# A change to a kernel

A Trainium2 kernel in raw Bass. Each change is traced through the code before it is run; then its result is given, and at the end why.

## The inputs

From the reference program:

~~~python
D_MODEL = 1024
BATCH = 1
SEQ = 256
DEPTH = 2
MEM_LEN = 256
RNN_WIDTH = D_MODEL
RNN_BLOCKS = 4
RNN_BLOCK = RNN_WIDTH // RNN_BLOCKS
CONV_WIDTH = 4
LRU_C = 8.0
HEAD_DIM = 64
N_Q_HEADS = D_MODEL // HEAD_DIM
N_KV_HEADS = 2
GROUP = N_Q_HEADS // N_KV_HEADS
ATTN_WIDTH = N_Q_HEADS * HEAD_DIM
KV_WIDTH = N_KV_HEADS * HEAD_DIM
WINDOW = 128
BLOCK = 128
ROPE_THETA = 500000.0
ROT_DIM = HEAD_DIM // 4
IN_COLS = 2 * RNN_WIDTH + ATTN_WIDTH + 2 * KV_WIDTH + 2 * D_MODEL
CROSS_HEADS = 4
CROSS_HEAD_DIM = D_MODEL // CROSS_HEADS
CROSS_WIDTH = CROSS_HEADS * CROSS_HEAD_DIM
D_FF = -(-8 * D_MODEL // (3 * 256)) * 256
LN_EPS = 1e-5
DEEPNORM_ALPHA = (2 * DEPTH) ** 0.25
DEEPNORM_BETA = (8 * DEPTH) ** -0.25
NEG_INF = -1e30
DEPTH_2 = 1
GRID_W = 64
CTX_LEN = 256
MIX_W = D_MODEL
NA_HEADS = 8
NA_HEAD_DIM = 64
NA_W = NA_HEADS * NA_HEAD_DIM
NA_KH = 8
NA_KW = 16
SGU_GROUPS = 8
SGU_W = MIX_W - NA_W
SGU_GROUP_DIM = SGU_W // SGU_GROUPS
SGU_CHUNK = 128
N_GROUPS = 4
def setup_inputs(seed=0):
    out = dict(first_inputs(seed))
    for name, value in second_inputs(seed + 1).items():
        if name != "x":
            out[name + "_2"] = value
    return out
def setup_inputs(seed=0):
    import zlib
    import numpy as np
    out = dict(_drawn_inputs(seed))
    spreads = {}
    factors = {'conv_b': 6.834,
     'b_rg': 42.13,
     'b_ig': 28.933,
     'sinks': 8.0,
     'q_gain_2': 8.0,
     'k_gain_2': 8.0,
     'rpb_2': 8.0,
     'sgu_ln_2': 200.0,
     'sgu_b_2': 200.0,
     'out_gain_2': 70.4,
     'rg_b_2': 200.0,
     're_b_2': 200.0,
     'rg_w_2': 5.676,
     're_w_2': 6.408,
     'w1_2': 4.788,
     'w3_2': 4.336,
     'w2_2': 4.396}
    for name, (base, spread) in spreads.items():
        noise = np.random.default_rng([zlib.crc32(name.encode()), seed]).standard_normal(out[name].shape)
        drawn = base * np.exp(spread * noise) if base else spread * noise
        out[name] = __import__('jax').numpy.asarray(drawn.astype(out[name].dtype))
    for name, factor in factors.items():
        out[name] = (out[name] * factor).astype(out[name].dtype)
    return out
~~~

## The kernel

This version passes the check below. Parts that the changes do not touch are left out, as marked.

~~~python
from contextlib import ExitStack
import numpy as np
import concourse.bass as bass
from concourse import mybir
F = mybir.dt.float32
R = mybir.dt.float32r
ALU = mybir.AluOpType
ACT = mybir.ActivationFunctionType
AX = mybir.AxisListType
S = 256
D = 1024
DEPTH = 2
ALPHA = float((2 * DEPTH) ** 0.25)
LN_EPS = 1e-5
EPS = 1e-6
DFF = 2816
# ... lines 17 to 32 stand in the diff
                plan.append((a, e, r, 512, ((j * 256, 256), (a2, j * 256, 256))))
        def down(c):
            e, j = (l, c) if split is None else (c // split, c % split)
            plan.append((b, e, j * 256, 256, ((0, 1024),)))
        for c in range(n):
# ... lines 38 to 51 stand in the diff
        plan.append(("w_in", l, 0, 1024, ((3072, 256),)))
        plan.append(("w_rg", l, 0, 1024, ((0, 256),)))
        plan.append(("w_ig", l, 0, 1024, ((0, 256),)))
        for c in range(4):
            wide("w_in", l, 3328 + c * 512)
        for c in range(2):
            wide("w_br_rnn", l, c * 512)
        for c in range(4):
            wide("ckv_w", l, c * 512)
        for c in range(2):
# ... lines 62 to 82 stand in the diff
class Queue:
    def __init__(self, sem):
        self.sem, self.n, self.items, self.seen = sem, 0, [], {}
    def wait(self, tokens):
        for t in tokens:
            if t is None:
                continue
            if isinstance(t, list):
                self.wait(t)
                continue
            sem, value = t
            if self.seen.get(id(sem), 0) < value:
                self.seen[id(sem)] = value
                self.items.append(lambda e, sem=sem, value=value: e.wait_ge(sem, value))
    def put(self, fn, waits, inc=True):
        self.wait(waits)
        if inc:
            self.n += 1
            sem = self.sem
            self.items.append(lambda e: fn(e).then_inc(sem, 1))
            return (sem, self.n)
        self.items.append(fn)
        return None
    def last(self):
        return (self.sem, self.n)
def build(nc, ins, outs):
    ctx = ExitStack()
    with ctx:
        def sb(name, shape, dt=F):
            return ctx.enter_context(nc.sbuf_tensor(name, shape, dt))
        def sem(name):
            return ctx.enter_context(nc.semaphore(name))
        raw = sb("raw", [128, RAW, 2048])
        whs = sb("whs", [128, SPL, 2048], R)
        wls = sb("wls", [128, SPL, 2048], R)
        h = sb("h", [128, 2, D])
        P0 = [sb(f"P0{k}", [128, 8, S], R) for k in "hl"]
        P1 = [sb(f"P1{k}", [128, 8, S], R) for k in "hl"]
        memT = sb("memT", [128, 8, S])
        arena = sb("arena", [128, 6144])
        lnb = sb("lnb", [128, 2, D])
        ident = sb("ident", [128, 128])
        smask = sb("smask", [128, 256])
        rope = sb("rope", [128, 2, 2, 8])
        vec = sb("vec", [128, 2 * NVEC + 66])
        sink = sb("sink", [128, DEPTH, 16])
        sp8 = sb("sp8", [128, 2, 16])
        sm = sb("sm", [128, 704])
        mhalf = sb("mhalf", [128, 8])
        rw = sb("rw", [128, 8, 20])
        rwh = sb("rwh", [128, 8, 20], R)
# ... lines 134 to 140 stand in the diff
        tail = tail_room.enter_context(nc.sbuf_tensor("tail", [128, 16896 - 6144], F))
        banks = [ctx.enter_context(nc.psum_tensor(f"bank{i}", [128, 512], F)) for i in range(8)]
        PE, AC, VE, GP = (Queue(sem(n)) for n in ("s_pe", "s_act", "s_dve", "s_pool"))
        SP = Queue(None)
        s_raw = [sem(f"s_raw{i}") for i in range(RAW)]
        s_out = sem("s_out")
        def arr(off, *shape):
            n = 1
            for x in shape:
                n *= x
            v = tail[:, off - 6144:off - 6144 + n] if off >= 6144 else arena[:, off:off + n]
            if len(shape) == 2:
                v = v.rearrange("p (a b) -> p a b", a=shape[0])
            if len(shape) == 3:
                v = v.rearrange("p (a b c) -> p a b c", a=shape[0], b=shape[1])
            return v
        def mm(out, lhsT, rhs, start, stop, *w, inc=False, skip=False):
            return PE.put(lambda e: e.matmul(out, lhsT, rhs, start=start, stop=stop, skip_group_check=skip), w, inc)
        def tr(out, in_, *w, inc=False):
            n = in_.shape[0]
            return PE.put(lambda e: e.transpose(out, in_, ident[0:n, 0:n]), w, inc)
        def act(out, in_, func, *w, bias=0.0, scale=1.0, acc=None):
            if acc is None:
                return AC.put(lambda e: e.activation(out, in_, func, bias=bias, scale=scale), w)
            return AC.put(lambda e: e.activation(out, in_, func, bias=bias, scale=scale, accum_out=acc), w)
        def tt(out, a, b, op, *w):
            return VE.put(lambda e: e.tensor_tensor(out, a, b, op), w)
        def ts(out, a, s1, s2, op0, op1, *w):
            if s2 is None:
                return VE.put(lambda e: e.tensor_scalar(out, a, s1, None, op0), w)
            return VE.put(lambda e: e.tensor_scalar(out, a, s1, s2, op0, op1), w)
        def stt(out, a, s, b, op0, op1, *w):
            return VE.put(lambda e: e.scalar_tensor_tensor(out, a, s, b, op0, op1), w)
        def red(out, a, op, *w):
            return VE.put(lambda e: e.tensor_reduce(out, a, AX.X, op), w)
        def vcopy(out, a, *w):
            return VE.put(lambda e: e.tensor_copy(out, a), w)
# ... lines 178 to 186 left out
        def load(dst, src, *w, s=None):
            q = sem(s)
            SP.wait(w)
            SP.items.append(lambda e: e.dma_start(dst, src).then_inc(q, 16))
            return (q, 16)
        def rows_of(ap, n, off=0):
            return bass.AP(ap.tensor, off, [[0, 128], [1, n]])
# ... lines 194 to 197 left out
        def mm3(out, x, w, start, stop, *waits, inc=False, skip=False):
            mm(out, x[0], w[0], start, False, *waits, skip=skip)
            mm(out, x[0], w[1], False, False, skip=skip)
            return mm(out, x[1], w[0], False, stop, inc=inc, skip=skip)
        def split(pair, src, *w, free=None, mul=None):
# ... lines 203 to 209 left out
        plan = stream_plan()
        NU = len(plan)
# ... lines 212 to 219 left out
        raw_free = [None] * NU
        spl_free = [None] * len(order)
        split_tok = {}
        state = {"start": None, "half": 0, "slow": False, "dma": 0, "split": 0, "take": 0, "pace": 1, "n": 0}
        def here(n):
            return (s_raw[n % RAW], 16 * (n // RAW + 1))
        def emit_dma():
            while state["dma"] < NU:
                n = state["dma"]
                if n >= RAW and raw_free[n - RAW] is None:
                    return
                state["dma"] += 1
                SP.wait([raw_free[n - RAW] if n >= RAW else None])
                SP.items.append(lambda e, n=n: e.dma_start(raw[:, n % RAW, :], ins["ws"][n])
                                .then_inc(s_raw[n % RAW], 16))
        def split_half():
            i = state["split"]
# ... lines 237 to 242 stand in the diff
                if used[j] is not None and free is None:
                    return False
# ... lines 245 to 251 stand in the diff
            if f:
                state["split"] += 1
                split_tok[n] = [split_tok[n], tok]
                raw_free[n] = tok
                emit_dma()
            else:
                split_tok[n] = tok
            return True
        def pump():
            while split_half():
                pass
        def feed(k):
# ... lines 264 to 269 stand in the diff
            if n not in split_no:
                return n, raw[:, n % RAW, :].rearrange("p (k c) -> p k c", k=k), here(n)
            while state["split"] <= split_no[n]:
                assert split_half()
            return n, [x.rearrange("p (k c) -> p k c", k=k) for x in slots[slot_of[n][0]]], split_tok[n]
        def release(n, tok):
            if n in split_no:
                spl_free[split_no[n]] = tok
                if not state["slow"]:
                    pump()
            else:
                raw_free[n] = tok
                emit_dma()
        side = []
        def tick():
            state["n"] += 1
            if state["n"] % state["pace"] == 0 and side and next(side[0], "end") == "end":
                side.pop(0)
            if state["slow"]:
                feed(1)
        def finish_side():
            while side:
                if next(side[0], "end") == "end":
                    side.pop(0)
        bankfree = [[] for _ in range(8)]
        c_ident = load(ident[:, :], ins["ident"], s="d_ident")
        c_cond = load(sm[:, 640:656], ins["cond"], s="d_cond")
        xr = ins["x"].rearrange("a (t p) d -> p (a t) d", p=128)
        c_h = [load(h[:, t, :], xr[:, t, :], s=f"d_h{t}") for t in range(2)]
        SP.items.append(lambda e: e.dma_start(raw[:, 0, :], ins["ws"][0]).then_inc(s_raw[0], 16))
        state["dma"] = 1
        emit_dma()
        c_vec = load(vec[:, :], ins["vecs"], s="d_vec")
        ctm = lnb[:, :, :]
        c_mem = load(ctm, ins["mem"].rearrange("a (t p) d -> p (a t) d", p=128), s="d_mem")
        c_mask = load(smask[:, :], ins["smask"], s="d_mask")
        c_rope = load(rope[:, :, :, :], ins["rope"], s="d_rope")
        c_sink = load(sink[:, :, :].rearrange("p a b -> p (a b)"), rows_of(ins["sinks"], 32), s="d_sink")
# ... lines 308 to 313 stand in the diff
        fm_tmp = [None, None]
        def to_fm(src, t, ks, dst, *w, free=None, scale=None, shift=None, mul=None, tb=(7, 6), tmp=None):
            tok = []
            for g in range(0, len(ks), 4):
                i = (g // 4) % 2
                b = tb[(g // 4) % len(tb)]
                bank = banks[b]
                for j in range(4):
                    k = ks[g + j]
                    p = tr(bank[:, j * 128:(j + 1) * 128], src[:, k * 128:(k + 1) * 128],
                           c_ident, list(w), bankfree[b], inc=(j == 3))
                ps = bank[:, :].rearrange("p (a b) -> p a b", a=4)
                k = ks[g]
                ix = (slice(None), slice(k, k + 4), slice(t * 128, (t + 1) * 128))
                if not isinstance(dst, list):
                    v = copy_by(g // 4, dst[ix], ps, p, free)
# ... lines 330 to 333 left out
                else:
                    q = tmp[:, i * 512:(i + 1) * 512].rearrange("p (a b) -> p a b", a=4)
                    for j in range(4):
                        s_, b_ = scale[:, k + j:k + j + 1], (0.0 if shift is None else shift[:, k + j:k + j + 1])
# ... lines 338 to 346 left out
        def gemm_tm(name, srcs, bank_of, evac, cols=512, by_src=False):
            per = 2048 // cols
            units = [take(name, per) for _ in range(8 // per)]
            last = len(units) - 1
            for ui, i in ([(u, i) for i in range(len(srcs)) for u in range(last + 1)] if by_src else
                          [(u, i) for u in range(last + 1) for i in range(len(srcs))]):
                n, w, tok = units[ui]
# ... lines 354 to 366 left out
        def gemm_fm(name, x, ready, bank2, evac):
            units = [take(name, 4) for _ in range(2)]
            for ui, (n, w, tok) in enumerate(units):
                for ct in range(4):
                    b = bank2[ct // 2]
                    out = banks[b][:, (ct % 2) * 256:(ct % 2) * 256 + 256]
                    for kk in range(4):
                        k = ui * 4 + kk
                        m = mm3(out, part(w, slice(None), kk, slice(ct * 128, (ct + 1) * 128)),
                                part(x, slice(None), k), k == 0 and ct % 2 == 0, k == 7,
                                tok, ready, bankfree[b] if k == 0 else None, skip=True,
                                inc=(kk == 3 and ct % 2 == 1))
# ... lines 379 to 386 left out
        L = {"lnb": None, "P1": None, "h": [[c_h[0]], [c_h[1]]]}
# ... lines 388 to 405 left out
        def normalise(l, which, rs, gb, out, free, fm=True):
# ... lines 407 to 409 left out
            for t in range(2 if fm else 0):
                tok, turned[t] = to_fm(h[:, t, :], t, range(8), P0, rs[t], free=free, scale=vec[:, vo:vo + 8],
                                       shift=vec[:, vo + 8:vo + 16], tmp=arr(A_Q, 1024))
                out["t"].append(tok)
                yield
            for t in range(2):
                x = h[:, t, :]
                v = tt(x, x, lnb[:, 0, :], ALU.mult, rs[t], gb, turned[t])
                v = tt(x, x, lnb[:, 1, :], ALU.add, v)
                L["h"][t] = [v]
                L["lnb"] = v
                yield
# ... lines 422 to 464 stand in the diff
        V_CW, V_CB, V_RG, V_IG, V_LAM = 0, 32, 40, 48, 56
        def softplus_setup():
            lam = [vec[:, l * NVEC + V_LAM:l * NVEC + V_LAM + 8] for l in range(2)]
            y, z, z2, p, q = (smv(100 + 16 * i, 16) for i in range(5))
            for l in range(2):
                s_ = slice(8 * l, 8 * l + 8)
                a = act(y[:, s_], lam[l], ACT.Abs, c_vec)
                m = ts(q[:, s_], lam[l], -1.0, 0.0, ALU.mult, ALU.max, c_vec)
            a = act(y, y, ACT.Exp, a, scale=-1.0)
            v = ts(z, y, 2.0, None, ALU.add, None, a)
# ... lines 475 to 477 left out
            v = ts(p, z2, 1.0 / 19, 1.0 / 17, ALU.mult, ALU.add, v)
# ... lines 479 to 486 left out
        def mem_setup():
            M = {}
            toks = []
            for t in range(2):
                tok, p = to_fm(ctm[:, t, :], t, range(8), memT, c_mem, tb=(5, 4))
# ... lines 492 to 494 left out
        def mixer(l, ready, phase):
# ... lines 496 to 499 left out
            C = {}
# ... lines 501 to 541 left out
            def rotate():
                k3 = qkv[:, :, 0:1152].rearrange("p t (n d) -> p t n d", d=64)
                for t in range(2):
                    x1, x2 = k3[:, t, :, 0:8], k3[:, t, :, 8:16]
                    c, s_ = (bcast_mid(rope[:, t, i, :], 18) for i in range(2))
# ... lines 547 to 549 left out
                    a2 = tt(tmp[2], x2, c, ALU.mult, C.get("rot"))
                    b2 = tt(tmp[3], x1, s_, ALU.mult, C.get("rot"))
                    a = tt(x1, tmp[0], tmp[1], ALU.subtract, a, b, b2)
                    C["rot"] = tt(x2, tmp[2], tmp[3], ALU.add, a2, b2)
            def gates(name, dst, vb, key):
                n, w, tok = take(name, 8)
                for b4 in range(4):
# ... lines 557 to 561 left out
                    for ct in range(2):
                        f = 2 * b4 + ct
                        s_ = act(dst[:, f, :], banks[b][:, ct * 256:ct * 256 + 256], ACT.Sigmoid, m, phase,
# ... lines 565 to 572 left out
            def recurrence():
                for f in range(8):
                    a1 = act(tn[:, f, :], ra[:, f, :], ACT.Tanh, C["r"], phase, c_sp,
                             scale=sp8[:, 0, 8 * l + f:8 * l + f + 1])
                    a2 = act(ra[:, f, :], ra[:, f, :], ACT.Exp, a1, scale=sp8[:, 1, 8 * l + f:8 * l + f + 1])
                    if f % 2:
                        s_ = slice(f - 1, f + 1)
# ... lines 580 to 614 left out
            def attention():
# ... lines 616 to 643 left out
                def scores(i):
# ... lines 645 to 653 left out
                    s_ = Sb[i % 3].rearrange("p (a b) -> p a b", a=nh)
# ... lines 655 to 662 left out
                    for j in range(nh):
                        a = act(s_[:, j, :], s_[:, j, :], ACT.Exp, v, bias=nm[:, o + 2 * j:o + 2 * j + 1],
                                acc=den[:, o + 2 * j:o + 2 * j + 1])
                    exp_tok[i] = a
                def turn(i):
                    s_ = Sb[i % 3]
                    for j in range(4):
                        m = tr(banks[7][:, j * 128:(j + 1) * 128], s_[:, j * 128:(j + 1) * 128], exp_tok[i],
                               bankfree[7], inc=(j == 3))
                    sfree[i % 3] = m
                    a = copy_by(i, PTb[i % 2], banks[7][:, :].rearrange("p (a b) -> p a b", a=4), m,
                                ptfree[i % 2], e0)
                    bankfree[7] = [a]
                    pt_tok[i] = a
# ... lines 677 to 763 left out
            L["P1"] = PE.last()
            src = [(P0, t, mfm[t]) for t in range(2)]
            gemm_tm("w_out", src, lambda i: i, res_evac(rs, 0))
            gemm_tm("w_out", src, lambda i: 2 + i, res_evac(rs, 1), by_src=True)
            return C, gb, rs
        def cross(l, C, gb, rs):
            kT, v_tm = arr(6144, 8, 256), arr(8192, 2, D)
            qT, Pb = arr(0, 8, 256), arr(2048, 8, 256)
# ... lines 772 to 780 stand in the diff
                    f = c * 4 + j * 2
                    X[("q", f // 2)] = copy_by(j, qT[:, f:f + 2, :], ps, m, mend)
                    return [X[("q", f // 2)]]
                return evac
            for c in range(2):
                gemm_fm("cq_w", P0, N["t"], (2 * c, 2 * c + 1), q_evac(c))
            den, mx, nm = smv(256, 8), smv(264, 8), smv(272, 8)
            def attend():
                pt = {}
                ptfree = [None, None]
                def scores(t, hp):
                    b = 6 + t
                    for j in range(2):
                        hd = 2 * hp + j
                        for k in range(2):
                            m = mm(banks[b][:, j * 256:(j + 1) * 256], qT[:, 2 * hd + k, t * 128:(t + 1) * 128],
                                   kT[:, 2 * hd + k, :], k == 0, k == 1, C["k"], X[("q", hd)], bankfree[b],
                                   inc=(j == 1 and k == 1))
                    ps = banks[b][:, :].rearrange("p (a b) -> p a b", a=2)
# ... lines 800 to 809 left out
                def turn(hd):
                    b = 4 + hd % 2
                    for t in range(2):
                        for k in range(2):
                            m = tr(banks[b][:, (2 * k + t) * 128:(2 * k + t + 1) * 128],
                                   Pb[:, 4 * t + hd, k * 128:(k + 1) * 128], X[(t, hd // 2)], bankfree[b],
                                   inc=(t == 1 and k == 1))
                    a = copy_by(hd, PTb[hd % 2], banks[b][:, :].rearrange("p (a b) -> p a b", a=4), m,
                                ptfree[hd % 2], mend)
                    bankfree[b] = [a]
                    pt[hd] = a
                def weigh(hd):
# ... lines 822 to 829 left out
                    ps = banks[b][:, :].rearrange("p (a b) -> p a b", a=2)
# ... lines 831 to 838 left out
                turn(0)
                turn(1)
                yield
                for hd in range(2, 6):
                    weigh(hd - 2)
                    if hd < 4:
                        turn(hd)
                    if hd % 2:
                        yield
# ... lines 848 to 854 stand in the diff
            oT = [[X[("o", hd)] for hd in range(2)], [X[("o", hd)] for hd in range(2, 4)]]
            src = [(P1, t, oT) for t in range(2)]
            gemm_tm("co_w", src, lambda i: i, res_evac(rs, 0))
# ... lines 858 to 865 stand in the diff
            hb = arr(0, 4, 256)
            sb_ = arr(1024, 4, 256)
            start = now()
            done = {}
            def turn_hidden(c):
                p = c % 2
                for t in range(2):
                    for k in range(2):
                        m = tr(banks[7][:, (2 * k + t) * 128:(2 * k + t + 1) * 128],
                               hb[:, (2 * c + t) % 4, k * 128:(k + 1) * 128], done[("hid", c, t)], bankfree[7],
                               inc=(t == 1 and k == 1))
                done[("tr", c)] = m
                a = split(part(P1, slice(None), slice(2 * p, 2 * p + 2)),
                          banks[7][:, :].rearrange("p (a b) -> p a b", a=2), m, free=[start, done.get(("B", c - 2))])
                bankfree[7] = [a]
                done[("hT", c)] = a
            def up_chunk(c):
                units = [take(up, 4) for _ in range(2)]
                for ui, t in ((0, 0), (0, 1), (1, 0), (1, 1)):
                    b = 4 + (2 * c + t) % 3
                    n, w, tok = units[ui]
# ... lines 887 to 910 left out
            def down_chunk(c):
# ... lines 912 to 914 left out
                n, w, tok = take(down, 2)
# ... lines 916 to 942 left out
        Q = {"sq": None}
# ... lines 944 to 953 left out
        for l in range(DEPTH):
            C, gb, rs = mixer(l, hT, now())
            if l == DEPTH - 1:
                c_ctx = load(ctxr, ins["ctx"].rearrange("a (t p) d -> p (a t) d", p=128), C["attn_end"], s="d_ctx")
            tok = cross(l, C, gb, rs)
            if l == DEPTH - 1:
                Q["ph"] = now()
                def ctx_rows():
                    for t in range(2):
                        cn.append(rms_rows(2 + t, ctxr[:, t, :], D, ctxr[:, t, :], c_ctx))
# ... lines 964 to 966 left out
            done = mlp(NFC, "ffn_wi", "ffn_wo", tok, None)
            rs = {}
            for t in range(2):
                for n in range(2):
                    bankfree[2 * n + t] = ln_half(rs, t, n, banks[2 * n + t], done[("acc", t, n)])
            N = {}
# ... lines 973 to 996 stand in the diff
                    free=[L["P1"], v2, v1], tb=(7, 6), tmp=arr(A_Q, 1024))[0]
        kT, vt, qT = arr(6144, 4, 512), arr(8192, 4, 512), arr(5120, 4, 256)
        sqb = arr(4096, 512)
        nrm = [arr(512 * i, 512) for i in range(4)]
        ona = memT[:, 0:4, :].rearrange("p a b -> p (a b)").rearrange("p (t d) -> p t d", t=2)
        ub, vb = arr(A_Q, 2, 512), arr(A_Q + 1024, 2, 512)
        Z = {}
        def rms_heads(i, bank, m, dst, gain, kcol):
            ps = bank[:, :].rearrange("p (a b) -> p a b", a=8)
            a = act(sqb, bank[:, :], ACT.Square, m, ph, Z.get("sq"))
            s8, r8 = smv(216 + 8 * (i % 2), 8), smv(232 + 8 * (i % 2), 8)
            v = red(s8, sqb.rearrange("p (a b) -> p a b", a=8), ALU.add, a)
            Z["sq"] = v
            v = ts(s8, s8, 1.0 / 64, EPS, ALU.mult, ALU.add, v)
            g = gtt(r8, s8, mhalf[:, 0:8], ALU.pow, v)
            nb = nrm[i]
            v = tt(nb.rearrange("p (a b) -> p a b", a=8), ps, bcast(r8, 64), ALU.mult, g, Z.get(("n", i)), ph)
            def turn():
                yield
                b = 6 + i % 2
                for j in range(4):
                    t_ = tr(banks[b][:, j * 128:(j + 1) * 128], nb[:, j * 128:(j + 1) * 128], v, bankfree[b], inc=(j == 3))
                Z[("n", i)] = t_
                e_ = ts(dst[:, :, kcol:kcol + 128], banks[b][:, :].rearrange("p (a b) -> p a b", a=4), gain, None,
                        ALU.mult, None, t_, ph)
                bankfree[b] = [e_]
                Z["qk"] = e_
# ... lines 1024 to 1047 stand in the diff
                               free=[v1] + ph, tb=(5, 4), tmp=arr(A_Q, 1024))[0]
                yield
        side.append(x_fm())
        xsrc = [(P0, t, xT[t]) for t in range(2)]
        both = [(P1, t, cT[t]) for t in range(2)] + xsrc
        kcol = (256, 384, 0, 128)
        def v2_evac(i, bank, m):
# ... lines 1055 to 1061 stand in the diff
            def evac(i, bank, m):
                Z[key if key == "u" else (key, i)] = act(dst[:, i, :], bank[:, :],
                                                         ACT.Gelu_apprx_tanh if key == "u" else ACT.Copy, m, ph)
                return [AC.last()]
            return evac
        gemm_tm("w_in_2", xsrc, lambda i: i, gelu_evac(ub, "u"))
        finish_side()
        ph2 = now()
        Sb = [arr(512 * i, 512) for i in range(3)]
        PTb = [arr(1536 + 512 * i, 4, 128) for i in range(2)]
        mx2, nm2, dn2 = smv(256, 16), smv(272, 16), smv(288, 16)
        y2 = arr(2560, 2, D)
        sq = arr(A_Q + 2048, 512)
        ws = memT[:, 4:8, :].rearrange("p a b -> p (a b)").rearrange("p (a b) -> p a b", a=8)
        c_ws = load(ws, ins["sgu_w"], ph2, s="d_ws")
        lnw = arr(4608, 512)
        c_lnw = load(lnw, rows_of(ins["sgu_ln"], 512), ph2, s="d_lnw")
        Q["ph"] = ph2
        def attention2():
# ... lines 1081 to 1083 left out
            def scores(i):
# ... lines 1085 to 1089 left out
                s_ = Sb[i % 3]
# ... lines 1091 to 1097 left out
            def turn(i):
                for j in range(4):
                    m = tr(banks[7][:, j * 128:(j + 1) * 128], Sb[i % 3][:, j * 128:(j + 1) * 128], ex[i], bankfree[7],
                           inc=(j == 3))
                sfree[i % 3] = m
                a = act(PTb[i % 2], banks[7][:, :].rearrange("p (a b) -> p a b", a=4), ACT.Copy, m, ptfree[i % 2], ph2)
                bankfree[7] = [a]
                pt[i] = a
# ... lines 1106 to 1149 left out
        for t in range(2):
            Z["vs", t] = act(vb[:, t, :], vb[:, t, :], ACT.Gelu_apprx_tanh, Z["vs", t])
        for t in range(2):
            g_ = gating(t)
            next(g_)
            side.append(g_)
        finish_side()
        yt = [to_fm(y2[:, t, :], t, range(8), P0, Z[("na", 0)], Z[("na", 1)], Z[("sg", t)], scale=ogain, free=xfree,
                    tmp=arr(A_GATE, 1024))[0] for t in range(2)]
        ysrc = [(P0, t, yt[t]) for t in range(2)]
        Q["ph"] = now()
        xs = arr(2560, 2, D)
        sq = arr(5120, D)
        xn_ = {}
        mo = [arr(512 * i, 512) for i in range(4)]
        def merge_evac(c):
# ... lines 1166 to 1172 stand in the diff
                return [v]
            return evac
        for c in range(2):
            state["slow"] = c == 1
            if c == 0:
                cst = arr(2048, 384)
                c_cst = load(cst, ins["cst"], Q["ph"], s="d_cst")
            gemm_tm("w_out_2", ysrc, lambda i, c=c: 2 * c + i, merge_evac(c), by_src=c == 1)
        yfree = PE.last()
        fT = []
        for t in range(2):
            fT.append(to_fm(xs[:, t, :], t, range(8), P0, xn_[t], scale=cols[:, 40:48], shift=cols[:, 32:40],
                            free=[yfree, v3], tmp=arr(A_GATE, 1024))[0])
# ... lines 1186 to 1189 left out
        rows = [p[:, :, :].rearrange("p a b -> p (a b)").rearrange("p (t d) -> p t d", t=2) for p in P1]
        rfree = now()
        for i in range(8):
            p, t, g = i // 4, (i // 2) % 2, i % 2
            b = (6, 7, 5)[i % 3]
            for j in range(4):
                k = 4 * g + j
                m_ = tr(banks[b][:, j * 128:(j + 1) * 128], f32(P0[p][:, k, t * 128:(t + 1) * 128]), fT[t], bankfree[b],
                        inc=(j == 3))
# ... lines 1199 to 1207 left out
        bankfree[4] = [v]
# ... lines 1209 to 1230 left out
        v = stt(w4, o1, -2.0, e4, ALU.mult, ALU.add, v)
        v = first_max(o2, w4, v)
        v = tt(o1, o1, o2, ALU.add, v)
        def spread(dst, e_, v):
            p0 = list(e_.ap[0])
            a = bass.AP(e_.tensor, e_.offset, [p0, [4, 2], [0, 4], [1, 4]])
            b = bass.AP(oh.tensor, oh.offset, [p0, [4, 2], [1, 4], [0, 4]])
            return tt(dst.rearrange("p (t g e) -> p t g e", t=2, g=4), a, b, ALU.mult, v)
        mask, slot, cmax, gs = smv(336, 32), smv(368, 32), smv(552, 1), smv(304, 16)
        vm = spread(mask, o1, v)
        v = tt(o1, o1, e4, ALU.mult, vm)
        v = red(s1, o1, ALU.add, v)
        v = recip(s2, s1, v)
        v = tt(s2, s2, ptop, ALU.mult, v)
# ... lines 1245 to 1253 stand in the diff
                m = mm(banks[4][:, 16 * dst:16 * dst + 16], a, mask[:, 16 * t:16 * t + 16], j == 0, j == len(pairs) - 1,
                       vm, c_cst, bankfree[4], inc=(j == len(pairs) - 1))
        v = stt(slot, banks[4][:, 0:32], 1.0, mask, ALU.add, ALU.mult, m)
        v1_ = red(cmax, banks[4][:, 32:48], ALU.max, m)
        bankfree[4] = [v, v1_]
        cnt, ends, begins, place = smv(96, 16), smv(112, 16), smv(128, 16), smv(144, 32)
        first, second = smv(176, 2), smv(178, 2)
        c_ = vcopy(cnt, banks[4][:, 32:48], m)
        bankfree[4] = [v, v1_, c_]
        d_ = VE.put(lambda e: e.tensor_tensor_scan(ends, ones[:, 0:16], cnt, 0.0, ALU.mult, ALU.add), [c_, c_cst])
        d_ = tt(begins, ends, cnt, ALU.subtract, d_)
        v_off = vcopy(offi[:, :], begins, d_)
        v_flag = ts(flag[:, :], cmax, 128.0, None, ALU.is_le, None, v1_)
# ... lines 1267 to 1271 left out
        v_place = tt(second, second, first, ALU.subtract, a_, d_)
        v_slot = ts(slot, slot, -1.0, None, ALU.add, None, v, v_place)
        def finish(done):
            fo = [arr(4096 + 512 * i, 512) for i in range(4)]
            for t in range(2):
# ... lines 1277 to 1287 stand in the diff
        Pall = sb("Pall", [128, 2, 512], R)
        Y = [[sb(f"Y{i}{k}", [128, 1024], R) for k in "hl"] for i in range(2)]
        more = [sb(f"more{i}", [128, 2048], R) for i in range(2)]
        start = now()
        state["start"] = start
        slots += [(more[0][:, :], more[1][:, :])]
        used += [None]
        def sparse():
            hb, sb_ = arr(0, 2, 256), arr(1024, 2, 256)
            T, done = {}, {}
            xall = [arr(2432, 5, 640), memT[:, :, :].rearrange("p a b -> p (a b)")[:, 0:1920].rearrange("p (a b) -> p a b", a=3)]
            count = arr(5632, 512)
            parts = ((0, 0, 5), (1, 5, 8))
            def g_(*key):
                return T.get(key)
# ... lines 1303 to 1341 left out
            def turn_onehot(e):
                for t in range(2):
                    tr(banks[6][:, t * 128:(t + 1) * 128], f32(Pm[:, t, :]), T["P", e], bankfree[6])
                for t in range(2):
                    m = mm(banks[6][:, 256:257], f32(Pm[:, t, :]), gate[:, 16 * t + e:16 * t + e + 1], t == 0, t == 1,
                           v_gate, inc=(t == 1))
# ... lines 1348 to 1384 left out
            def down(e, c):
                n, w, tok = take("w2_2", 2)
# ... lines 1387 to 1399 left out
            def scatter(e):
                for hf in range(2):
                    for t in range(2):
                        b = 2 * hf + t
                        for p in range(2):
                            m = mm(banks[b][:, :], back(e % 2)[:, t, :], Y[e % 2][p][:, hf * 512:(hf + 1) * 512],
                                   e == 0 and p == 0, e == NEXP - 1 and p == 1, T["y", e, hf], T["B", e],
                                   bankfree[b] if e == 0 else None, inc=(p == 1))
                        done[("acc", t, hf)] = m
                T["sc", e] = m
# ... lines 1410 to 1414 left out
            onehot(1)
            state["slow"] = True
            feed(2)
            for e in range(NEXP):
                up(e, 0)
# ... lines 1420 to 1427 stand in the diff
                    pick(e + 1)
# ... lines 1429 to 1434 stand in the diff
                        onehot(e + 2)
                feed(2)
            scatter(NEXP - 1)
            finish(done)
        def dense():
            finish(mlp(2 * NEXP, "w1_2", "w2_2", fT, lambda c, t: gate[:, 16 * t + c // 2:16 * t + c // 2 + 1],
                       paired=True))
        engines = (SP, AC, VE, PE)
        for q in engines:
            q.wait([v_flag])
        saved = [(q.n, dict(q.seen), q.items) for q in engines]
        kept = (dict(state), list(raw_free), list(spl_free), dict(split_tok), [list(b) for b in bankfree],
                list(used), dict(slot_of))
# ... lines 1448 to 1489 left out
def _layout(x):
    f32 = np.float32
    w = {k: np.asarray(v) for k, v in x.items()}
    plan = stream_plan()
# ... lines 1494 to 1497 left out
    for i, (name, l, r, rows, runs) in enumerate(plan):
# ... lines 1499 to 1504 left out
    cols = []
# ... lines 1506 to 1543 left out
def kernel(**inputs):
# ... lines 1545 to 1548 left out
    arrays, ins = {}, {}
# ... lines 1550 to 1552 left out
        ins[name] = nc.dram_tensor(f"in_{name}_dram", a.shape, _mybir.dt.from_np(a.dtype), kind="ExternalInput").ap()
# ... lines 1554 to 1557 left out
~~~

## The check

Each version is built for the chip and then run in the instruction-level simulator with its race detector on. The run must end, and the outputs must be finite and agree with the reference within bounds. A version can fail by a data race, a semaphore race, a deadlock, NaN or inf, wrong values, a read of memory that it has not written, or a refusal by the build. The simulator fills memory that was never written with NaN and refuses most reads of bytes that still belong to an earlier tile.

## Change 1, to the kernel above

~~~diff
--- before.py
+++ after.py
@@ -17,16 +17,16 @@
 NFC = DFF // 256
 NEXP = 16
 NEG = -1e30
-ADA = ((0, 1, 2, 3), (6, 7, 8, 9))
+ADA = ((0, 1, 2, 3), (4, 5, 6, 7, 8, 9, 10, 11))
 RAW = 3
 SPL = 3
-WHOLE = ("w_ada_2", "w_rg", "w_ig")
+WHOLE = ("w_rg", "w_ig")
 def stream_plan():
     plan = []
     def wide(name, l, col, rows=1024):
         for r in range(0, rows, 512):
             plan.append((name, l, r, 512, ((col, 512),)))
-    def mlp(a, a2, b, l, n, split):
+    def mlp(a, a2, b, l, n, split, beside=()):
         def up(c):
             e, j = (l, c) if split is None else (c // split, c % split)
             for r in (0, 512):
@@ -38,14 +38,14 @@
             up(c)
             if split is None and c:
                 down(c - 1)
+                per = -(-2 * len(beside) // 8)
+                for i in range(per * (c - 1), min(per * c, 2 * len(beside))):
+                    plan.append(("w_ada_2", 0, 512 * (i % 2), 512, ((512 * beside[i // 2], 512),)))
             if split and c % 2:
                 down(c - 1)
                 down(c)
         if split is None:
             down(n - 1)
-    def ada(*chunks):
-        for c in chunks:
-            wide("w_ada_2", 0, c * 512)
     for l in range(DEPTH):
         for c in range(6):
             wide("w_in", l, c * 512)
@@ -62,21 +62,15 @@
             wide("w_br_attn", l, c * 512)
         for c in range(2):
             wide("w_out", l, c * 512)
-        ada(ADA[l][0])
         for c in range(2):
             wide("cq_w", l, c * 512)
-        ada(ADA[l][1])
         for c in range(2):
             wide("co_w", l, c * 512)
-        ada(ADA[l][2])
-        mlp("ffn_wi", "ffn_wi+", "ffn_wo", l, NFC, None)
-        ada(ADA[l][3])
-    ada(4, 5)
+        mlp("ffn_wi", "ffn_wi+", "ffn_wo", l, NFC, None, ADA[l])
     for c in (1, 2, 0, 3, 4):
         wide("w_in_2", 0, c * 512)
     for c in range(2):
         wide("w_out_2", 0, c * 512)
-    ada(10, 11)
     mlp("w1_2", "w3_2", "w2_2", 0, 2 * NEXP, 2)
     return plan
 NVEC = 112
@@ -134,7 +128,7 @@
         rwl = sb("rwl", [128, 8, 20], R)
         pos = sb("pos", [128, 2, 4])
         sel = sb("sel", [2, 128])
-        row = sb("row", [2, 512])
+        allone = sb("allone", [128, 128])
         flag = sb("flag", [128, 1], mybir.dt.int32)
         offi = sb("offi", [128, 16], mybir.dt.int32)
         tail_room = ctx.enter_context(ExitStack())
@@ -237,6 +231,15 @@
             if i >= len(order) or order[i] >= state["dma"]:
                 return False
             n = order[i]
+            f = state["half"]
+            if plan[n][0] == "w_ada_2":
+                tok = modulate_half(n, f)
+                state["half"] = 1 - f
+                if f:
+                    state["split"] += 1
+                    raw_free[n] = tok
+                    emit_dma()
+                return True
             if n not in slot_of:
                 j = used.index(min(used, key=lambda x: -1 if x is None else x))
                 free = state["start"] if used[j] is None else spl_free[used[j]]
@@ -245,7 +248,6 @@
                 used[j] = i
                 slot_of[n] = (j, free)
             j, free = slot_of[n]
-            f = state["half"]
             c = slice(f * 1024, (f + 1) * 1024)
             tok = split([x[:, c] for x in slots[j]], raw[:, n % RAW, c], here(n), free=free)
             state["half"] = 1 - f
@@ -264,6 +266,8 @@
             for _ in range(k):
                 split_half()
         def take(name, k):
+            while plan[state["take"]][0] == "w_ada_2":
+                state["take"] += 1
             n = state["take"]
             assert plan[n][0] == name, (plan[n], name)
             state["take"] += 1
@@ -308,6 +312,7 @@
         c_sel = load(sel[:, :], ins["sel"], s="d_sel")
         c_pos = load(pos[:, :, :].rearrange("p a b -> p (a b)"), ins["pos"], s="d_pos")
         c_rw = load(rw[:, :, :], ins["rw"], s="d_rw")
+        c_one = GP.put(lambda e: e.memset(allone[:, :], 1.0), [])
         c_mh = GP.put(lambda e: e.memset(mhalf[:, :], -0.5), [])
         def copy_by(i, out, in_, *w):
             return act(out, in_, ACT.Copy, *w) if i % 2 == 0 else vcopy(out, in_, *w)
@@ -422,43 +427,52 @@
         cs = smv(640, 16)
         c_cs = act(cs, cs, ACT.Silu, c_cond)
         cols = smv(560, 64)
-        A = {"row": None, "turn": []}
+        A = {}
         V2 = 2 * NVEC
         b_ada, ogain, qg, kg, sgb = (vec[:, V2 + a:V2 + b] for a, b in
                                      ((0, 48), (48, 56), (56, 57), (57, 58), (58, 66)))
-        def turn_row():
-            while A["turn"]:
-                A["turn"].pop()()
-        def ada_row(b=4):
-            turn_row()
-            for ui in range(2):
-                n, w, tok = take("w_ada_2", 4)
-                for kk in range(4):
-                    k = 4 * ui + kk
-                    m = mm(banks[b][0:2, :], cs[:, 2 * k:2 * k + 2], w[:, kk, :], k == 0, k == 7, tok, c_cs,
-                           bankfree[b] if k == 0 else None, inc=(kk == 3))
-                release(n, m)
-                tick()
-            a = act(row[:, :], banks[b][0:2, :], ACT.Copy, m, A["row"])
-            bankfree[b] = [a]
-            return a
-        def ada_cols(c, b=4, b2=5):
-            a = ada_row(b)
-            pump()
-            def turn():
-                for j in range(4):
-                    m = tr(banks[b2][:, 2 * j:2 * j + 2], row[:, j * 128:(j + 1) * 128], a, c_ident, bankfree[b2],
-                           inc=(j == 3))
-                A["row"] = m
-                ps = banks[b2][:, 0:8].rearrange("p (a b) -> p a b", a=4)
-                o = 4 * c if c < 4 else 32 + 4 * (c - 6)
-                bb = b_ada[:, 4 * c:4 * c + 4]
-                v = tt(cols[:, o:o + 4], ps[:, :, 0], bb, ALU.add, m, c_vec)
-                if c < 4:
-                    v = tt(cols[:, 16 + o:20 + o], ps[:, :, 1], bb, ALU.add, m)
-                bankfree[b2] = [v]
-                A[c] = v
-            A["turn"].append(turn)
+        A_SUM = 10240
+        def sums(l, c, j=0):
+            i = c - ADA[l][0] if l else 4 * j + c
+            return arr(A_SUM + 512 * i, 512)
+        def modulate_start(l, free):
+            z = GP.put(lambda e: e.memset(arr(A_SUM, 4096), 0.0), [free])
+            at = tail[0:1, A_SUM - 6144:A_SUM - 6144 + 4096]
+            if l:
+                A["start", l] = [load(at, ins["b_ada"][0:1, 2048:6144], z, s="d_ba1")]
+            else:
+                A["start", l] = [load(at[:, 2048 * j:2048 * j + 2048], ins["b_ada"][0:1, 0:2048], z, s=f"d_ba0{j}")
+                                 for j in range(2)]
+        def modulate_half(n, f):
+            c, r = plan[n][4][0][0] // 512, plan[n][2]
+            l = c >= 4
+            for kk in (2 * f, 2 * f + 1):
+                k = r // 128 + kk
+                w = raw[:, n % RAW, kk * 512:(kk + 1) * 512]
+                for j in range(1 if l else 2):
+                    o = sums(l, c, j)
+                    A["sum", c, j] = stt(o, w, cs[:, 2 * k + j:2 * k + j + 1], o, ALU.mult, ALU.add, here(n), c_cs,
+                                         A["start", l], A.get(("sum", c, j)))
+            return [A["sum", c, j] for j in range(1 if l else 2)]
+        def modulate_cols(l, b):
+            pairs = [(c, 0) for c in (6, 7, 8, 9)] if l else [(c, j) for j in range(2) for c in range(4)]
+            for i, (c, j) in enumerate(pairs):
+                for q in range(4):
+                    m = mm(banks[b][:, 4 * i + q:4 * i + q + 1], sums(l, c, j)[:, q * 128:(q + 1) * 128], allone[:, 0:1],
+                           True, True, A["sum", c, j], c_one, bankfree[b], inc=(q == 3))
+            if l:
+                v = vcopy(cols[:, 32:48], banks[b][:, 0:16], m)
+            else:
+                v = vcopy(cols[:, 0:32], banks[b][:, 0:32], m)
+            bankfree[b] = [v]
+            A["cols", l] = v
+        def modulate_rows(dst, *w):
+            for i, c in enumerate((4, 5, 10, 11)):
+                b = (4, 5, 0, 2)[i]
+                m = mm(banks[b][:, :], allone[:, :], sums(1, c), True, True, A["sum", c, 0], c_one, bankfree[b], inc=True)
+                a = act(dst[:, i // 2, (i % 2) * 512:(i % 2) * 512 + 512], banks[b][:, :], ACT.Copy, m, list(w))
+                bankfree[b] = [a]
+                A["rows", i // 2] = a
         A_XC, A_RA, A_I, A_T, A_G = 0, 2048, 4096, 6144, 8192
         A_GATE = 10240
         A_Q = 14336
@@ -772,9 +786,8 @@
             PTb = [arr(4096 + 512 * i, 4, 128) for i in range(2)]
             X, N = {}, {}
             mend = C["attn_end"]
+            modulate_start(l, [PE.last(), mend])
             side.append(normalise(l, 1, rs, gb, N, PE.last()))
-            tick()
-            ada_cols(ADA[l][0])
             finish_side()
             def q_evac(c):
                 def evac(j, ps, m):
@@ -848,7 +861,6 @@
             at = attend()
             next(at)
             side.append(at)
-            ada_cols(ADA[l][1], 0, 1)
             finish_side()
             gb = load_ln(l, 2)
             rs = {}
@@ -858,8 +870,6 @@
             gemm_tm("co_w", src, lambda i: 2 + i, res_evac(rs, 1), by_src=True)
             L["P1"] = PE.last()
             side.append(normalise(l, 2, rs, gb, N, PE.last()))
-            tick()
-            ada_cols(ADA[l][2])
             finish_side()
             return N["t"]
         def mlp(nch, up, down, ready, gate, paired=False):
@@ -973,24 +983,22 @@
             side.append(normalise(l, 3, rs, gb, N, PE.last(), fm=l < DEPTH - 1))
             if l < DEPTH - 1:
                 tick()
-            ada_cols(ADA[l][3])
+            modulate_cols(l, 4)
             finish_side()
             hT = N["t"]
-        turn_row()
+        gab = lnb
+        modulate_rows(gab, L["lnb"])
         ph = now()
         bias = arr(A_GATE, 2, 8, 256)
         c_bias = load(bias, ins["bias"], ph, s="d_bias")
-        gab = lnb
-        c_gab = [load(gab[:, i, :], rows_of(ins["b_ada"], D, o), L["lnb"], s=f"d_gab{i}")
-                 for i, o in enumerate((2048, 5120))]
         rb = smv(400, 20)
         c_rb = [load(smv(400, 4), rows_of(ins["rg_b"], 4), ph, s="d_rb0"),
                 load(smv(404, 16), rows_of(ins["re_b"], 16), ph, s="d_rb1")]
         xs = arr(2048, 2, D)
         Q["ph"] = ph
-        v1 = ts(cols[:, 8:16], cols[:, 8:16], 1.0, None, ALU.add, None, [A[c] for c in range(4)])
+        v1 = ts(cols[:, 8:16], cols[:, 8:16], 1.0, None, ALU.add, None, A["cols", 0])
         v2 = ts(cols[:, 24:32], cols[:, 24:32], 1.0, None, ALU.add, None, v1)
-        v3 = ts(cols[:, 40:48], cols[:, 40:48], 1.0, None, ALU.add, None, [A[c] for c in range(6, 10)])
+        v3 = ts(cols[:, 40:48], cols[:, 40:48], 1.0, None, ALU.add, None, A["cols", 1])
         xn = [rms_rows(t, h[:, t, :], D, xs[:, t, :], L["h"][t]) for t in range(2)]
         def ctx_fm(t):
             return to_fm(ctxr[:, t, :], t, range(8), P1, cn[t], scale=cols[:, 24:32], shift=cols[:, 16:24],
@@ -1024,24 +1032,9 @@
                 yield
             side.append(turn())
             return [v]
-        B_ADA = ((3, 2), (0, 1))
-        def ada_wide(i, o):
-            a = ada_row(B_ADA[i][0])
-            if i == 0:
-                pump()
-            def spread_row():
-                b = B_ADA[i][1]
-                m = mm(banks[b][:, :], sel[:, :], row[:, :], True, True, a, c_sel, bankfree[b], inc=True)
-                A["row"] = m
-                g_ = gab[:, i, o * 512:(o + 1) * 512]
-                v = tt(g_, g_, banks[b][:, :], ALU.add, m, c_gab)
-                bankfree[b] = [v]
-                Z[("g", i)] = v
-            A["turn"].append(spread_row)
         cT, xT = [], [[], []]
         for o in range(2):
             cT.append(ctx_fm(o))
-            ada_wide(0, o)
         def x_fm():
             for t in range(2):
                 xT[t] += to_fm(xs[:, t, :], t, range(8), P0, xn[t], scale=cols[:, 8:16], shift=cols[:, 0:8],
@@ -1055,7 +1048,6 @@
             Z["v"] = copy_by(i, vt[:, (i + 2) % 4, :], bank[:, :], m, ph, Z.get("v"))
             return [Z["v"]]
         gemm_tm("w_in_2", both, lambda i: i, lambda i, bank, m: rms_heads(i, bank, m, kT, kg, kcol[i]))
-        turn_row()
         gemm_tm("w_in_2", both, lambda i: (4, 5, 0, 1)[i], v2_evac)
         gemm_tm("w_in_2", xsrc, lambda i: 2 + i, lambda i, bank, m: rms_heads(i, bank, m, qT, qg, i * 128))
         def gelu_evac(dst, key):
@@ -1166,7 +1158,7 @@
             def evac(t, bank, m):
                 s_ = slice(c * 512, (c + 1) * 512)
                 o = mo[2 * c + t]
-                v = tt(o, bank[:, :], gab[:, 0, s_], ALU.mult, m, Z[("g", 0)], Q["ph"])
+                v = tt(o, bank[:, :], gab[:, 0, s_], ALU.mult, m, A["rows", 0], Q["ph"])
                 Z[("x", t, c)] = tt(h[:, t, s_], h[:, t, s_], o, ALU.add, v)
                 if c:
                     xn_[t] = rms_rows(t, h[:, t, :], D, xs[:, t, :], Z[("x", t, 0)], Z[("x", t, 1)])
@@ -1245,9 +1237,6 @@
         v = tt(o1, o1, bcast(s2, 4), ALU.mult, v)
         v_gate = spread(gate, o1, v)
         state["slow"] = False
-        for o in range(2):
-            ada_wide(1, o)
-        turn_row()
         tri, ones, iota = cst[:, 0:128], cst[:, 128:256], cst[:, 256:384]
         for dst, pairs in ((0, ((tri, 0),)), (1, ((ones, 0), (tri, 1))), (2, ((ones, 0), (ones, 1)))):
             for j, (a, t) in enumerate(pairs):
@@ -1277,11 +1266,12 @@
                 for n in range(2):
                     s_ = slice(n * 512, (n + 1) * 512)
                     o = fo[2 * n + t]
-                    v = tt(o, banks[2 * n + t][:, :], gab[:, 1, s_], ALU.mult, done[("acc", t, n)], Z[("g", 1)])
+                    v = tt(o, banks[2 * n + t][:, :], gab[:, 1, s_], ALU.mult, done[("acc", t, n)], A["rows", 1])
                     v = tt(h[:, t, s_], h[:, t, s_], o, ALU.add, v)
                 SP.wait([v])
                 SP.items.append(lambda e, t=t: e.dma_start(outs[0][0, t * 128:(t + 1) * 128, :], h[:, t, :])
                                 .then_inc(s_out, 16))
+            SP.wait([c_sel])
             SP.items.append(lambda e: e.wait_ge(s_out, 32))
         tail_room.close()
         Pm = sb("Pm", [128, 2, 128], R)
@@ -1420,8 +1410,6 @@
                 up(e, 1)
                 feed(1)
                 down(e, 0)
-                if e:
-                    scatter(e - 1)
                 turn_hidden(e, 1)
                 feed(1)
                 if e + 1 < NEXP:
@@ -1429,6 +1417,8 @@
                 feed(1)
                 down(e, 1)
                 feed(1)
+                if e:
+                    scatter(e - 1)
                 if e + 1 < NEXP:
                     turn_onehot(e + 1)
                     if e + 2 < NEXP:
~~~

### Trace

1. The diff in order.
- `ADA`, `WHOLE`, `stream_plan`: ada units move inside the ffn streams and join the split order.
- `row` becomes `allone` [128,128].
- `split_half`: ada units go to `modulate_half`.
- `take` skips ada units.
- `c_one`: a GpSimd memset.
- The ada functions become running sums at `A_SUM` = 10240, plus column and row matmuls on bank 4 and on banks 4, 5, 0, 2.
- `cross`: `modulate_start` added, three `ada_cols` calls dropped.
- Layer tail and second block: `modulate_cols`, `modulate_rows`; `gab` written by ScalarE; `ada_wide` dropped.
- `merge_evac` and `finish` wait on `A["rows", …]`; SP waits on `c_sel`.
- `scatter(e - 1)` moves after `down(e, 1)`.

2. Are all ada units streamed exactly once? Layer 0 has 4 chunks, so 8 units and `per` = 1: c=1 gives i=0, c=4 gives i=3, c=8 gives i=7, c=9 gives an empty range. Layer 1 has 16 units and `per` = 2: c=1 gives 0,1 and c=8 gives 14,15. `NFC` is 11, so c reaches 10. The total is 24, as before. Later `take` calls for chunks 9 and 10 force every ada unit through `while state["split"] <= split_no[n]`, so the sums are complete before `modulate_cols`.

3. Can `modulate_half` run before `A["start", l]` exists? `modulate_start` sits at the head of `cross`. After it come four cq_w units, four co_w units, two ups of two units and one down before the first ada unit. `pump` can run ahead only three split slots, so at w_out it reaches cq_w at most. The key exists.

4. Does skipping the slot break the pools? The ada branch returns before `used.index`; `used` keeps split indices of non-ada units, whose `spl_free` is set by `release`. No `spl_free` of an ada unit is consulted. `raw_free[n] = tok` is a nonempty list, which `Queue.wait` unrolls. The second half's tokens have larger VectorE counts than the first half's, and each stt waits on the previous sum of the same chunk, so a raw slot is refilled only after its readers. The `assert split_half()` can fail for lack of a DMA only if raw n-3 is unreleased, and ada units release at once.

5. Indices. For f=0, kk is 0,1, and for f=1 it is 2,3, over `raw[:, slot, kk*512:…]`. With r=512, k = 4+kk, the same rows as the old `4 * ui + kk`. Scalar `cs[:, 2k+j]` replaces matmul column j. Layer 0: `i = 4j+c`, spanning 0..7. Layer 1: `c-4`, spanning 0..7. Bias 0:2048 is loaded for both j; 2048:6144 covers chunks 4..11. It enters on partition 0 only and the ones matmul sums partitions, so it counts once. Columns: layer 0 fills 0..15 for j=0 and 16..31 for j=1; layer 1 puts chunks 6..9 at 32..47. These match the old offsets. Rows: chunks 4,5 go to `gab[:,0]` and 10,11 to `gab[:,1]`, the old offsets 2048 and 5120. The layout line for `b_ada` is left out; the two-dimensional index fits the leading depth axis that plan entries use.

6. Is 10240..14335 free from `cross` to the rows? `kT` ends at 8192, `v_tm` at 10240, and the normalise temporary starts at 14336. `hb` and `sb_` are in the arena; `mlp` also serves `dense` after `tail_room.close()`, where tail scratch would collide with `Pm`. Could `ctxr` lie there? `bias` at `A_GATE` is loaded after `ph` while `ctx_fm` still reads `ctxr`, so the earlier version would already have overwritten it. The same argument places the rms scratch elsewhere. The scratch of `ln_half` is in left-out lines.

7. Who orders the memset against the mixer's gates? It waits `PE.last()` and `mend`. The last w_out matmuls read P0 after `mfm` tokens, so that PE count lies behind the gate reads. The bias DMA waits on the memset, the stts on the DMA's full 16. Layer 0's sums are read by PE before the next mixer's `now()`; layer 1's rows are read before `ph`, which the `bias` load waits for. Neither SP nor GpSimd waits on anything issued later.

8. PSUM. In `modulate_cols` 16 or 32 one-column matmuls with start and stop share bank 4. The Trainium skill's PSUM page says `first_mm` clears bits over the bank and not data; none of these accumulates afterwards, so the columns stand. The last incrementing matmul covers the earlier ones, since that skill's TensorE page has MATMULs complete in program order. `bankfree[4]` guards the start, and the vcopy is released through `bankfree`. Rows are 512 fp32, one bank each, with `bankfree` waits on 4, 5, 0 and 2. ScalarE writes SBUF `lnb` after `L["lnb"]`, the last VectorE reader. `A["rows", i]` keeps the later activation's token; its queue is strict FIFO, and the second half finishing implies the first.

9. New operands: stt takes two SBUF tensors from partition 0 and a [128,1] fp32 scalar, legal on VectorE. `allone` is written by GpSimd and every reader waits `c_one`. It takes 512 bytes where `row` took 2048, so space shrinks.

10. Removed waits: `c_gab` and `Z[("g", …)]` are replaced by the rows tokens at both readers; `v1` and `v3` wait on the column tokens. `c_sel` has no reader left, and SP waits for it in `finish`. No printed line still calls `turn_row`.

11. Does moving `scatter(e - 1)` lose a WAR token? At e=1, scatter(0) reads `Y[0]` and `back(0)`. Before its new place come `down(1,·)`, on `Y[1]`, and `pick(2)`. `Y[0]` is next written by down(2), in the next iteration, and `turn_onehot(2)` follows scatter(0) still. So `g_("sc", …)` finds its entry for both. At e=15, scatter(14), then scatter(15), then `finish`. Banks 0 to 3 accumulate in unchanged order. The bodies of `pick` and `down` are partly left out.

12. The riskiest new access is the sum buffer at 10240 reusing the gates' bytes; `[PE.last(), mend]` before it and `ph` after it close it on the printed lines. What remains open is left-out scratch and the `b_ada` shape. The forecast is that the version passes.

Verdict before the run: it passes the check (chance of passing: 80 in 100).

### Result

The version passed the check. It also gave the right result on a Trainium2 chip.

## Why change 1 passed

A near version failed with a semaphore race:

~~~text
SemaphoreRace: The program ends on core 0 but no engine of the core is ordered after these semaphore increments. Wait for each on core 0 before the program ends (a plain Pool drain also waits for Pool's own DMAs):
  semaphore $117 d_sel: SP (I-64) (incremented it to 16)
~~~

From that version to this one:

~~~diff
--- before.py
+++ after.py
@@ -1272,4 +1272,5 @@
                 SP.items.append(lambda e, t=t: e.dma_start(outs[0][0, t * 128:(t + 1) * 128, :], h[:, t, :])
                                 .then_inc(s_out, 16))
+            SP.wait([c_sel])
             SP.items.append(lambda e: e.wait_ge(s_out, 32))
         tail_room.close()
~~~

The easiest place to break is a load that lost its only printed consumer. `c_sel = load(sel[:, :], ins["sel"], s="d_sel")` still issues a DMA that raises `d_sel` to 16. Before the change, `spread_row` used it: its matmul read `sel[:, :]` and waited on `c_sel`, and later work and the final stores were ordered after that matmul. The change deletes `spread_row` and its calls but keeps the load. No printed line would then wait on `d_sel`.

The near version lacks exactly `SP.wait([c_sel])`, and its message names `d_sel`, incremented by SP I-64 to 16, with no engine ordered after it at the end. The rule comes from the message: some engine of the core must be ordered after a DMA's semaphore increment, such as this load's, before the program ends. The DMA page adds that only the full 16 means that all data landed.

In this version SP waits for 16 just before `e.wait_ge(s_out, 32)`. Both endings, `finish(done)` in `sparse` and `finish(mlp(...))` in `dense`, pass through that line.

The unused `sel` bytes harm no value. Whether the unwaited load would do harm on a chip was not run.

The trace in hindsight. The forecast was right. Step 10 decided it: "`c_sel` has no reader left, and SP waits for it in `finish`". It names the line but not what its absence would cause. Step 12 ranks the sum buffer as "the riskiest new access"; the near run ties a failure to `c_sel` and says nothing about that buffer. 

Recounted: 8 and 16 ada units make 24; `kT` ends at 8192 and `v_tm` at 10240; `allone` takes 512 bytes per partition against 2048 for `row`.

Steps 5, 6, 7 and 11 rested partly on left-out lines: the layout of `b_ada`, where `ctxr` and the `ln_half` scratch lie, the mixer's gate readers, and the bodies of `pick` and `down`. The pass settles these doubts for the path that the test took. The result does not say which of `sparse` and `dense` ran.

To carry over. When a change deletes the last consumer of a DMA-loaded tile but keeps the load, check that some engine still waits for that load's semaphore to reach 16 before every ending of the program.
